# A change to a kernel

A Trainium2 kernel in raw Bass. Each change is traced through the code before it is run; then its result is given, and at the end why.

## The inputs

From the reference program:

~~~python
D_MODEL = 1024
BATCH = 1
SEQ = 1024
DEPTH = 1
DEC_BATCH = 8
DEC_SEQ = 8
PAST_LEN = 1024
PAGE_SIZE = 128
HG_HEADS = 4
HG_DK = 128
HG_DV = 128
HG_KW = HG_HEADS * HG_DK
HG_WIDTH = HG_HEADS * HG_DV
HG_CHUNK = 32
FOX_HEADS = 8
FOX_DH = 64
FOX_WIDTH = FOX_HEADS * FOX_DH
Q_BLOCK = 128
D_FF = 4 * D_MODEL
N_BRANCH = 2
N_MOD = 6
RMS_EPS = 1e-6
SPLIT_SIZES = (HG_KW, HG_KW, HG_WIDTH, HG_WIDTH, FOX_WIDTH, FOX_WIDTH, FOX_WIDTH, FOX_HEADS, N_BRANCH * D_MODEL)
IN_COLS = sum(SPLIT_SIZES)
SPLIT_IDX = [int(i) for i in np.cumsum(SPLIT_SIZES)[:-1]]
kernel_name = "hybrid_hgrn2_fox_adaln_step"
_drawn_inputs = setup_inputs
def setup_inputs(seed: int = 0) -> dict:
    key = jax.random.key(seed)
    ks = jax.random.split(key, 32)
    f32 = jnp.float32
    def nrm(k, shape, scale):
        return jax.random.normal(k, shape, f32) * scale
    n_pages = PAST_LEN // PAGE_SIZE
    n_used = DEC_BATCH * n_pages
    n_phys = n_used + max(1, n_used // 4)
    page_table = jax.random.permutation(ks[0], n_phys)[:n_used].reshape(DEC_BATCH, n_pages).astype(jnp.int32)
    return {
        'x_prompt': nrm(ks[1], (BATCH, SEQ, D_MODEL), 1.0),
        'x_sample': nrm(ks[2], (DEC_BATCH, DEC_SEQ, D_MODEL), 1.0),
        'c_prompt': nrm(ks[3], (BATCH, D_MODEL), 1.0),
        'c_sample': nrm(ks[4], (DEC_BATCH, D_MODEL), 1.0),
        'cache_k': nrm(ks[5], (DEPTH, n_phys, PAGE_SIZE, FOX_HEADS, FOX_DH), 1.0),
        'cache_v': nrm(ks[6], (DEPTH, n_phys, PAGE_SIZE, FOX_HEADS, FOX_DH), 1.0),
        'cache_logf': jax.nn.log_sigmoid(2.0 + nrm(ks[7], (DEPTH, n_phys, PAGE_SIZE, FOX_HEADS), 1.0)),
        'state_hgrn': nrm(ks[8], (DEPTH, DEC_BATCH, HG_HEADS, HG_DK, HG_DV), 0.5),
        'page_table': page_table,
        'ada_w': nrm(ks[9], (DEPTH, D_MODEL, N_MOD * D_MODEL), 0.5 * D_MODEL ** -0.5),
        'ada_b': nrm(ks[10], (DEPTH, N_MOD * D_MODEL), 0.02),
        'norm_mix_pre': 1.0 + nrm(ks[11], (DEPTH, D_MODEL), 0.02),
        'norm_mix_post': 1.0 + nrm(ks[12], (DEPTH, D_MODEL), 0.02),
        'norm_mlp_pre': 1.0 + nrm(ks[13], (DEPTH, D_MODEL), 0.02),
        'norm_mlp_post': 1.0 + nrm(ks[14], (DEPTH, D_MODEL), 0.02),
        'w_in': nrm(ks[15], (DEPTH, D_MODEL, IN_COLS), D_MODEL ** -0.5),
        'hgrn_lower_bounds': nrm(ks[16], (DEPTH + 1, HG_KW), 0.1),
        'hgrn_onorm': 1.0 + nrm(ks[17], (DEPTH, HG_DV), 0.02),
        'fox_b_f': 2.0 + nrm(ks[18], (DEPTH, FOX_HEADS), 0.1),
        'w_br_h': nrm(ks[19], (DEPTH, HG_WIDTH, D_MODEL), HG_WIDTH ** -0.5),
        'w_br_f': nrm(ks[20], (DEPTH, FOX_WIDTH, D_MODEL), FOX_WIDTH ** -0.5),
        'w_out': nrm(ks[21], (DEPTH, D_MODEL, D_MODEL), D_MODEL ** -0.5),
        'w_mlp_up': nrm(ks[22], (DEPTH, D_MODEL, D_FF), D_MODEL ** -0.5),
        'w_mlp_down': nrm(ks[23], (DEPTH, D_FF, D_MODEL), D_FF ** -0.5),
    }
def setup_inputs(seed=0):
    import zlib
    import numpy as np
    out = dict(_drawn_inputs(seed))
    spreads = {}
    factors = {'norm_mix_pre': 2.936,
     'norm_mix_post': 62.491,
     'norm_mlp_pre': 80.337,
     'norm_mlp_post': 113.319,
     'hgrn_onorm': 23.368,
     'cache_v': 2.953,
     'cache_logf': 64.0,
     'cache_k': 3.017}
    for name, (base, spread) in spreads.items():
        noise = np.random.default_rng([zlib.crc32(name.encode()), seed]).standard_normal(out[name].shape)
        drawn = base * np.exp(spread * noise) if base else spread * noise
        out[name] = __import__('jax').numpy.asarray(drawn.astype(out[name].dtype))
    for name, factor in factors.items():
        out[name] = (out[name] * factor).astype(out[name].dtype)
    return out
~~~

## The kernel

This version passes the check below. Parts that the changes do not touch are left out, as marked.

~~~python
from contextlib import ExitStack
import concourse.bass as bass
from concourse import mybir
F32 = mybir.dt.float32
F32R = mybir.dt.float32r
BF16 = mybir.dt.bfloat16
I32 = mybir.dt.int32
ALU = mybir.AluOpType
ACT = mybir.ActivationFunctionType
AX = mybir.AxisListType.X
P = 128
NEG = -1e30
EPS = 1e-6
HG_CHUNK = 32
def build_layer(nc, x_prompt, x_sample, c_prompt, c_sample, cache_k, cache_v, cache_logf, state_hgrn, page_table,
# ... lines 16 to 24 left out
    NT = L // P
# ... lines 26 to 38 left out
    HS = TS // 4
    NHB = FF // (8 * P)
# ... lines 41 to 62 left out
    yp_v = y_prompt[0].rearrange("(t p) n -> p t n", p=P)
    ys_v = y_sample.rearrange("b l n -> (b l) n")
# ... lines 65 to 71 left out
    with ExitStack() as ctx:
# ... lines 73 to 128 left out
        def cut_r(at, n, rows=P):
# ... lines 130 to 157 left out
        x_landed = [sem(f"x_landed{i}") for i in range(NT // 2)]
# ... lines 159 to 189 left out
        y_ready, y_sq, y_rstd, x1_ready, x1_sq, x1_rstd, rows_calc, rows_tr, rows_stored, rows_landed = map(
            sem, ("y_ready", "y_sq", "y_rstd", "x1_ready", "x1_sq", "x1_rstd", "rows_calc", "rows_tr", "rows_stored",
                  "rows_landed"))
        x_stored = [sem(f"x_stored{i}") for i in range(3)]
        h2_scaled, h2_raw, h2_hi, pool_zeroed, hg_prep = map(
            sem, ("h2_scaled", "h2_raw", "h2_hi", "pool_zeroed", "hg_prep"))
        fin_scaled, fin_stored, fin_sample, fin_eps, merged_split = map(
            sem, ("fin_scaled", "fin_stored", "fin_sample", "fin_eps", "merged_split"))
        mw_landed = [sem(f"mw_landed{i}") for i in range(2)]
        mw_summed, mw_hi, mw_lo, prod_done, act_cp, fin_first, dve_read, y_added = map(
            sem, ("mw_summed", "mw_hi", "mw_lo", "prod_done", "act_cp", "fin_first", "dve_read", "y_added"))
# ... lines 201 to 206 left out
        def phase_end(eng, me, k, wait=True):
# ... lines 208 to 328 left out
        def words(at, *shape, rows=P, home=regions):
            n = 1
            for x in shape:
                n *= x
            i = max(j for j in range(len(regions)) if CUTS[j] <= at)
            assert at + n <= CUTS[i + 1]
            v = home[i][0:rows, at - CUTS[i]:at - CUTS[i] + n]
            if len(shape) == 2:
                v = v.rearrange("p (a b) -> p a b", b=shape[1])
            if len(shape) == 3:
                v = v.rearrange("p (a b c) -> p a b c", b=shape[1], c=shape[2])
            return v
        def words_r(at, *shape):
            return words(at, *shape, home=regions_r)
        def token_spread(v):
            return v.rearrange("p (j c) -> p j c", c=H)
        def tokens_of(v, s):
# ... lines 346 to 350 left out
            return v.rearrange(spread, c=H)[..., H - HS:H]
# ... lines 352 to 355 left out
            return merged[:, d, 0:L].rearrange("p (j c) -> p j c", c=2 * P), merged[:, d, L:T]
        def merged_tile(low, k, s):
            if ORDER[s] == NT:
                return merged_samples[low][:, k, :]
            return tokens_of((h_lo if low else h_hi)[:, k, :], s)
        mw_raw = [words(17408, 2, 8, P), words(27752, 2, 8, P)]
        RING = 4
        RING_AT = [19456, 20480, 21504, 22528]
        ring_hi = [words_r(at, 4, P) for at in RING_AT]
        ring_lo = [words_r(at + 512, 4, P) for at in RING_AT]
        w_sum = [words(at, 4, P) for at in (26632, 27144, 51688, 52200)]
        yT = words(29800, 4, 4, H)
        post2_T = words(29800, P, rows=KD * NC)
        u_new = words(34152, 8, H)
        job_copy = [words(23680 + 4 * H * i, 4, H) for i in range(2)]
        job_u2 = [words(25856 + H * i, H) for i in range(2)]
        C12, C11, C22, C21 = range(4)
        CELL = {(0, 0): C11, (0, 1): C12, (1, 0): C21, (1, 1): C22}
        U_AT = [36456 + 14 * H * k for k in range(4)]
        ut_h = [words_r(at, 4, H) for at in U_AT]
        ut_l = [words_r(at + 4 * H, 4, H) for at in U_AT]
        ub_h = [words_r(at + 8 * H, 3, H) for at in U_AT]
        ub_l = [words_r(at + 11 * H, 3, H) for at in U_AT]
        NQ = 16 * NHB
        NF = 5
        def job_list():
            yield "U", 0, 0, 0
            for g in range(2):
                for b in range(NHB):
                    for p in range(1, 4):
                        yield "U", g, b, p
                    if b < NHB - 1:
                        yield "U", g, b + 1, 0
                    elif g == 0:
                        yield "U", 1, 0, 0
                    for p in range(4):
                        yield "D", g, b, p
        JOBS = list(job_list())
        assert len(JOBS) == NQ
        def up_count(g, b, p):
            return 16 * g + 4 * b + p
        STEPS = [4 if kind == "U" else 7 for kind, g, b, p in JOBS]
        FIRST = [sum(STEPS[0:q]) for q in range(NQ + 1)]
        PRODUCTS = [(q, i) for q in range(NQ) for i in range(STEPS[q])]
        DOWN_NO = [sum(kind == "D" for kind, g, b, p in JOBS[0:q]) for q in range(NQ + 1)]
        EVICTED = [(q, i) for q in range(NQ) for i in range(4 if JOBS[q][0] == "U" else 7)]
        FIRST_BANK = FIRST
        def block_end(e):
            return FIRST[JOBS.index(("D", e // 16, e // 4 % 4, 3)) + 1]
        def finished_in(q):
            if q and JOBS[q - 1][0] == "U" and q - 1 != LAST_UP and JOBS[q][0] == "U":
                return JOBS[q - 1]
            if q > 4 and JOBS[q - 1][0] == "D" and JOBS[q][0] == "U":
                return JOBS[q - 5]
            return None
        LAST_UP = max(q for q in range(NQ) if JOBS[q][0] == "U")
        def act_evictions(q):
            return 4 * (q - DOWN_NO[q]) + DOWN_NO[q]
        def job_bank(m):
            return bank((4, 5, 2, 3, 0, 1)[m % 6], 0, H)
        def weight_of(n):
            q, i = PRODUCTS[n]
            raw = mw_raw[q % 2]
            if JOBS[q][0] == "U":
                return raw[:, i // 2, 4 * (i % 2):4 * (i % 2) + 4, :]
            return (raw[:, 0, 0:4, :], w_sum[0], w_sum[1], raw[:, 0, 4:8, :], w_sum[2], w_sum[3], raw[:, 1, 4:8, :])[i]
        A_DONE = JOBS.index(("D", 0, NHB - 1, 3)) + 1
        FIN_AT = [FIRST[A_DONE] + 2 * f for f in range(NF)]
        FIN_BANK = [[6, 6, 6, 6, 6], [6, 4, 2, 0, 6]]
        fin_tok = [[words(at, 1024, rows=P if f < 4 else 2 * HS)
                    for f, at in enumerate((U_AT[2], 23680, 23680 + 4 * H, 26632, 51688))],
# ... lines 427 to 432 stand in the diff
        def fin_psum(g, f):
            at = 512 * FIN_BANK[g][f]
            return psum[0:fin_rows(f), at:at + 1024]
        def pt_column(e, kb):
            low = (e // 2 + 1) // 2
            return 2048 + P * kb if kb < low else 2560 + P * (kb - low)
        def score_span(a):
            n = P * (a // 2 + 1)
            return 1024 * (a % 2) + (0 if n <= 512 else 512 - n // 2), n
        def by_batch(ap):
            return ap.rearrange("p (b l) -> p b l", l=LS)
        def per_batch(v, d):
            return v[:, d, 1:NC].unsqueeze(2).broadcast_to([P, NB, LS])
        block = ctx.enter_context(nc.Block())
        @block.sync
        def _(sp):
            sp.dma_start(c_rows[0:KD, :], c_prompt[0].rearrange("(k p) -> k p", p=P)).then_inc(c_landed, 16)
            sp.dma_start(c_rows[KD:NC * KD, :], c_sample.rearrange("b (k p) -> (b k) p", p=P)).then_inc(c_landed, 16)
            for t in range(0, NT, 2):
                sp.dma_start(xall[:, t, :], xp_v[:, t, :]).then_inc(x_landed[t // 2], 16)
            sp.sem_inc(raw_landed[0], 16)
            def load_ada(k):
                sp.dma_start(ada_ring[k % 6], ada_v[:, k, 0:2048]).then_inc(ada_landed[k % 6], 16)
            def load(n, slot, src, width=P):
                if not (isinstance(n, int) and n < 2):
                    sp.wait_ge(w_lo_ready, n - 1)
                    if not isinstance(n, int):
                        past_waits(sp, "sp")
                sp.dma_start(w_raw[:, slot, :].rearrange("p (k n) -> p k n", n=width), src)\
                    .then_inc(raw_landed[slot], 16)
            for k in range(4):
                load_ada(k)
            load(U_FOX, U_FOX % 2, w_in_v[:, :, O_FK:O_FK + P])
            for k in range(4, KD):
                if k >= 6:
                    sp.wait_ge(ada_used, k - 5)
                load_ada(k)
            for g in range(G):
                for j, off in enumerate((O_FK, O_FQ, O_FV)):
                    if g or j:
                        n, slot, _ = number(U_FOX, 0, 0, 3 * g + j)
                        load(n, slot, w_in_v[:, :, off + P * g:off + P * g + P])
            def load_heads(first, last):
                for i in range(first, last):
                    h, off = i // 4, (O_HF, O_HQ, O_HI, O_HG)[i % 4]
                    load(U_HG + i, (U_HG + i) % 2, w_in_v[:, :, off + P * h:off + P * h + P])
            def load_page(page, dst, src, landed, t):
                sp.dma_start(dst[:, t, :], src[bass.ds(page[t], 1), :, :].rearrange("a p n -> p (a n)"))\
                    .then_inc(landed[t // (NPG // 2)], 16)
            def load_pages(page, dst, src, landed, part):
                for t in range(NPG // 2 * part, NPG // 2 * part + NPG // 2):
                    load_page(page, dst, src, landed, t)
            def page_numbers(b):
                return [sp.value_load(pages[0:1, bass.ds(b * NPG + g, 1)], min_val=0, max_val=NPHYS - 1)
                        for g in range(NPG)]
            load_heads(0, 2)
            sp.wait_ge(pages_landed, 16)
            page = page_numbers(0)
            sp.wait_ge(qk_split, G)
            sp.wait_ge(new_stashed, G)
            sp.wait_ge(tok_copied, 6 * G)
            for t in range(6):
                load_page(page, sK, ck_v, sk_landed, t)
            sp.dma_start(k_sample[0].rearrange("b l h d -> (b l) (h d)"), k_new_tok[:, :]).then_inc(rows_stored, 16)
            sp.dma_start(v_sample[0].rearrange("b l h d -> (b l) (h d)"), v_new[:, :]).then_inc(rows_stored, 16)
            sp.wait_ge(lf_out_copied, 1)
            sp.dma_start(logf_prompt[0, 0].rearrange("(t p) h -> p t h", p=P),
                         lf_out[:, 0:NT * FH].rearrange("p (t h) -> p t h", h=FH)).then_inc(rows_stored, 16)
            sp.dma_start(logf_sample[0].rearrange("b l h -> (b l) h"), lf_out[0:TS, NT * FH:NT * FH + FH])\
                .then_inc(rows_stored, 16)
            sp.wait_ge(pv_done, NT * G)
# ... lines 504 to 511 left out
                load_pages(page, sK, ck_v, sk_landed, part)
            with sp.Fori(1, NB - 1) as b:
                page = page_numbers(b + 1)
                for part in range(2):
                    sp.wait_ge(sk_tr, 8 * b + (4 * part + 4))
                    past_waits(sp, "sp")
                    load_pages(page, sK, ck_v, sk_landed, part)
            load_heads(2, 4 * HH)
            with sp.Fori(0, KD // 2) as it:
                for dd in range(2):
                    for j in range(2):
                        n, slot, _ = number(U_MG, 4, it, 2 * dd + j)
                        load(n, slot, w_in_v[:, :, bass.ds((2 * it + dd) * P + (O_MG + j * D), P)])
            def load_out(k):
                load(U_OUT + k, (U_OUT + k) % 2, w_out_v[:, k:k + 1, :], width=1024)
            def load_x(s):
                src = xs_v if ORDER[s] == NT else xp_v[:, ORDER[s], :]
                sp.dma_start(x_tok[s % 3][0:token_rows(s), :], src).then_inc(x_landed[s % 3], 16)
            def load_rows(v, row_p, row_s, landed):
                sp.dma_start(row_p.rearrange("p (d x) -> p d x", x=P),
                             rows_of[0, v].unsqueeze(0).broadcast_to([P, KD, P])).then_inc(landed, 16)
                for b in range(NB):
                    sp.dma_start(row_s[LS * b:LS * b + LS, :].rearrange("p (d x) -> p d x", x=P),
                                 rows_of[1 + b, v].unsqueeze(0).broadcast_to([LS, KD, P])).then_inc(landed, 16)
            for k in range(4):
                load_out(k)
            for e in order:
                sp.wait_ge(done_of[e], 5)
            for s in range(3):
                load_x(s)
            load_out(4)
            sp.wait_ge(rows_stored, 64 + 16)
            for v in range(3):
                load_rows(v, rows_p[v], rows_s[v], rows_landed)
                load_out(5 + v)
            def load_weights(q):
                kind, g, b, p = JOBS[q]
                if q >= 2:
                    sp.wait_ge(mw_lo, FIRST[q - 1])
                for half in (1, 0):
                    if kind == "U":
                        at = P * (8 * b + 4 * half + p)
                        src = w_up_v[:, :, at:at + P]
                    else:
                        at = P * (4 * half + p)
                        src = w_dn_v[:, 8 * b:8 * b + 8, at:at + P]
                    sp.dma_start(mw_raw[q % 2][:, half, :, :], src).then_inc(mw_landed[q % 2], 16)
            def load_post2(g):
                sp.dma_start(post2_p[g].rearrange("p (d x) -> p d x", x=P),
                             rows_of[0, 3].unsqueeze(0).broadcast_to([P, KD, P])).then_inc(rows_landed, 16)
                for i in range(NB // 2):
                    sp.dma_start(post2_s[g][LS * i:LS * i + LS, :].rearrange("p (d x) -> p d x", x=P),
                                 rows_of[1 + 4 * g + i, 3].unsqueeze(0).broadcast_to([LS, KD, P]))\
                        .then_inc(rows_landed, 16)
            sp.wait_ge(w_lo_ready, U_OUT + KD)
            load_weights(0)
            for s in range(NT + 1):
                r = token_rows(s)
                if s == NT:
                    sp.wait_ge(y_ready, NT + 1)
                    load_weights(1)
                sp.wait_ge(x1_ready, s + 1)
                sp.dma_start(yp_v[:, ORDER[s], :] if r == P else ys_v, x_tok[s % 3][0:r, :]).then_inc(x_stored[s % 3], 16)
                if s + 3 < NT + 1:
                    sp.wait_ge(x_stored[s % 3], 16 * (s // 3 + 1))
                    sp.wait_ge(h2_scaled, s + 1)
                    load_x(s + 3)
            for q in range(2, NQ):
                load_weights(q)
                if q == A_DONE + 1:
                    sp.wait_ge(rows_stored, 64 + 32)
                    sp.wait_ge(prod_done, FIRST[A_DONE])
# ... lines 584 to 590 stand in the diff
            pool.drain()
            pool.affine_select(out=ident[:, :], in_=ident[:, :], compare_op=ALU.not_equal, fill=1.0, base=0,
                               pattern=[[-1, P]], channel_multiplier=1)
            pool.drain().then_inc(consts, 1)
            pool.memset(causal_neg[:, :], 0.0)
            pool.memset(ones[:, :], 1.0)
            pool.memset(tile_mask[:, :], 1.0)
            pool.memset(chunk_mask_s[:, :], 1.0)
            pool.memset(batch_mask[:, :], 1.0)
            pool.memset(new_neg_room[:, :], NEG)
            pool.memset(not_after[:, :, :], 1.0)
            pool.memset(pick_cols[:, :], 0.0)
            pool.memset(neg_pick_s[:, :], 0.0)
            pool.memset(half[:, :], -0.5)
            pool.drain()
            pool.affine_select(out=causal_neg[:, :], in_=causal_neg[:, :], compare_op=ALU.is_ge, fill=NEG, base=0,
                               pattern=[[-1, P]], channel_multiplier=1)
            def keep(ap, base, pattern, mul, fill):
                pool.affine_select(out=ap, in_=ap, compare_op=ALU.is_ge, fill=fill, base=base, pattern=pattern,
                                   channel_multiplier=mul)
            def chunks_only(ap, n, c):
                v = ap.rearrange("p (a b) -> p a b", b=c)
                keep(ap, 0, [[1, n]], -1, 0.0)
                pool.drain()
                keep(v, 0, [[-c, n // c], [0, c]], 1, 0.0)
                pool.drain()
            keep(tile_mask[:, :], 0, [[1, P]], -1, 0.0)
            chunks_only(chunk_mask_s[:, :], TS, LS)
            keep(batch_mask[:, :], 0, [[-LS, NB]], 1, 0.0)
            pool.drain()
            keep(batch_mask[:, :], LS - 1, [[LS, NB]], -1, 0.0)
            for part in range(4):
                pool.affine_select(out=pick_cols[:, :], in_=pick_cols[:, :], compare_op=ALU.not_equal, fill=-1.0,
                                   base=-32 * part, pattern=[[-1, FH + 2]], channel_multiplier=1)
                pool.drain()
            for b in range(NB):
                pool.affine_select(out=neg_pick_s[:, :].rearrange("p (g j q) -> p g j q", j=4, q=LS),
                                   in_=neg_pick_s[:, :].rearrange("p (g j q) -> p g j q", j=4, q=LS),
                                   compare_op=ALU.not_equal, fill=-1.0, base=-FH * b,
                                   pattern=[[-2, G], [-1, 4], [0, LS]], channel_multiplier=1)
                pool.drain()
            keep(not_after[:, :, :], 0, [[0, P // LS], [1, LS]], -1, 0.0)
            pool.tensor_copy(ident_b[:, :], ident[:, :])
            pool.drain().then_inc(consts, 1)
            pool.dma_start(pages[:, :], page_table.rearrange("(a b) g -> a (b g)", a=1)).then_inc(pages_landed, 16)
            pool.wait_ge(x_norm, 2)
            nc.gpsimd.tensor_tensor(stat[:, :], stat[:, :], half[:, :], ALU.pow).then_inc(x_norm, 1)
            phase_end(pool, "pool", 1)
            pool.memset(scan_ones, 1.0).then_inc(pool_zeroed, 1)
            for head in range(2):
                other = slice(64 * (1 - head), 64 * (1 - head) + 64)
                pool.memset(k_bias[head][other, :].bitcast(F32), 0.0)
            pool.drain().then_inc(pool_zeroed, 1)
            pool.wait_ge(pages_landed, 16)
            pool.wait_ge(lf_ready, 1)
            for b in range(NB):
                pool.dma_start(d_past[FH * b:FH * b + FH, PAST:PAST + LS], lf_T[:, L + LS * b:L + LS * b + LS])\
                    .then_inc(lf_new_moved, 16)
            def pick_heads(g):
                for head in range(2):
                    other = slice(64 * (1 - head), 64 * (1 - head) + 64)
                    pool.tensor_copy(q_pick[head][other, :],
                                     pick_cols[other, bass.ds(2 * g + head, 1)].broadcast_to([64, L]))
                pool.drain().then_inc(pick_set, 1)
            pool.wait_ge(lf_ready, 2)
            pick_heads(0)
            with pool.Fori(0, G // 2) as it:
                for gg in range(2):
                    g = 2 * it + gg
                    pool.wait_ge(acc_read, 6 * it + (U_FOX + 3 * gg + 3))
                    pool.tensor_copy(q_new[:, bass.ds(g, 1), :].rearrange("p a b -> p (a b)"), fqT[:, L:T])
# ... lines 662 to 737 left out
                pool.dma_start(v[:, HH:HH + G, :], w_bf_v[:, :, bass.ds(d * P, P)]).then_inc(br_landed[slot], 16)
            load_br(0, 0)
            load_br(1, 1)
            pool.memset(c_wide, 0.0)
            pool.drain()
            pool.tensor_copy(c_wide[:, :, 0:NC], c_act[:, :].rearrange("p (c k) -> p k c", k=KD)).then_inc(c_spread, 1)
            for i in range(4 * KD):
                if i >= 2:
                    pool.wait_ge(ada_used, KD + i - 1)
                k, at = 2 * (i % 4), P * NM1 + 512 * (i // 4)
                pool.dma_start(ada_rest[i % 2], ada_v[:, k:k + 2, at:at + 512]).then_inc(ada_rest_landed[i % 2], 16)
                d = (i - 5) // 4
                if i % 4 == 1 and 0 <= d < KD - 2:
                    pool.wait_ge(br_ready, 2 * d + 2)
                    load_br(d + 2, d % 2)
            phase_end(pool, "pool", 5)
            def rstd(cell, done):
                nc.gpsimd.tensor_scalar(cell, cell, EPS, None, ALU.add)
                pool.drain()
                nc.gpsimd.tensor_tensor(cell, cell, half[0:cell.shape[0], 0:1], ALU.pow).then_inc(done, 1)
            def y_scale(s):
                pool.wait_ge(y_sq, s + 1)
                rstd(stat[0:token_rows(s), s:s + 1], y_rstd)
            def x1_scale(s):
                pool.wait_ge(x1_sq, s + 1)
                rstd(stat2[0:token_rows(s), s:s + 1], x1_rstd)
            def add_shift(s):
                r = token_rows(s)
                pool.wait_ge(h2_scaled, s + 1)
                nc.gpsimd.tensor_add(y_tok[s % 3][0:r, :], y_tok[s % 3][0:r, :],
                                     (rows_p if r == P else rows_s)[2][0:r, :])
                pool.drain().then_inc(h2_raw, 1)
            pool.wait_ge(rows_landed, 16 * 3 * (NB + 1))
            for s in range(4):
                y_scale(s)
            for s in range(3):
                x1_scale(s)
            for s in range(3):
                add_shift(s)
            y_scale(4)
            for s in range(3, NT + 1):
                x1_scale(s)
                if s < NT:
                    add_shift(s)
                if s != 4 and s + (2 if s == 3 else 1) <= NT:
                    y_scale(s + (2 if s == 3 else 1))
            def sample_columns(g):
                pool.wait_ge(y_added, 4 * NHB * (g + 1))
                for (upper, half), cell in CELL.items():
                    pool.tensor_copy(y_samples[:, 4 * upper:4 * upper + 4, half, :], yT[:, :, cell, H - HS:H])
                pool.drain().then_inc(fin_sample, 1)
            def fin_scale(g, f):
                pool.wait_ge(y_sq, NT + 1 + NF * g + f + 1)
                cell = stat[0:fin_rows(f), f:f + 1]
                nc.gpsimd.tensor_scalar(cell, cell, EPS, None, ALU.add).then_inc(fin_eps, 1)
                pool.wait_ge(fin_eps, NF * g + f + 1)
                nc.gpsimd.tensor_tensor(cell, cell, half[0:fin_rows(f), 0:1], ALU.pow).then_inc(y_rstd, 1)
            def fin_store(g, f):
                pool.wait_ge(fin_scaled, NF * g + f + 1)
                dst = yp_v[:, 4 * g + f, :] if f < 4 else ys_v[2 * HS * g:2 * HS * (g + 1), :]
                pool.dma_start(dst, fin_tok[g][f], accum_op=ALU.add)\
                    .then_inc(fin_first if g == 0 and f == 0 else fin_stored, 16)
            for i in range(3):
                pool.wait_ge(x_stored[i], 16 * (NT + 1) // 3)
            sample_columns(0)
            for f in range(NF):
                fin_scale(0, f)
                fin_store(0, f)
            sample_columns(1)
            fin_scale(1, 0)
            fin_scale(1, 1)
# ... lines 809 to 816 stand in the diff
            def hi(base, per, it, j):
                n, slot, landed = number(base, per, it, j)
                split_hi(act, n, slot, landed)
            for t in range(1, NT, 2):
                act.dma_start(xall[:, t, :], xp_v[:, t, :]).then_inc(x_landed[t // 2], 16)
            act.dma_start(xs_tile, xs_v).then_inc(xs_landed, 16)
            def rows(at, n, src):
                act.dma_start(vec_rows[at:at + n, :], src).then_inc(vecs_landed, 16)
            rows(V_AB, NM, ada_b[0].rearrange("(k p) -> k p", p=P))
            rows(V_N1, KD, norm_mix_pre[0].rearrange("(k p) -> k p", p=P))
            rows(V_P1, KD, norm_mix_post[0].rearrange("(k p) -> k p", p=P))
            rows(V_N2, KD, norm_mlp_pre[0].rearrange("(k p) -> k p", p=P))
            rows(V_P2, KD, norm_mlp_post[0].rearrange("(k p) -> k p", p=P))
            rows(V_ON, 1, hgrn_onorm)
            rows(V_L0, 2 * HH, hgrn_lower_bounds[0:2].rearrange("r (h p) -> (r h) p", p=P))
            act.dma_start(fox_b[:, :], fox_b_f.rearrange("a h -> h a")).then_inc(vecs_landed, 16)
            act.dma_start(ff_w, w_in_v[:, :, O_FF:O_FF + FH]).then_inc(vecs_landed, 16)
            act.sem_inc(w_hi_ready, 1)
            act.wait_ge(dve_consts_ready, 1)
            act.wait_ge(vecs_tr, 1)
            ACTIVATE(c_act[:, :], bank(7, 0, NC * KD), ACT.Silu)
            ACTIVATE(c_pad[:, :, 0:NC], bank(7, 0, NC * KD).rearrange("p (c k) -> p k c", k=KD), ACT.Silu)
            act.drain().then_inc(c_ready, 1)
            for t in range(NT):
                if t % 2 == 0:
                    act.wait_ge(x_landed[t // 2], 32)
                ACTIVATE(junk, xall[:, t, :], ACT.Square, accum_out=stat[:, t:t + 1])
                act.drain()
            act.wait_ge(xs_landed, 16)
            ACTIVATE(junk[0:TS, :], xs_tile, ACT.Square, accum_out=stat[0:TS, NT:NT + 1])
            act.drain().then_inc(x_norm, 1)
            for t in range(NT):
                if t == 4:
                    act.wait_ge(vecs_tr, 2)
                    ACTIVATE(vec[:, :], bank(6, 0, NV), ACT.Copy).then_inc(vecs_copied, 1)
                act.wait_ge(h_tr, t + 1)
                ACTIVATE(x_cols[:, :, P * t:P * t + P], psum[:, 1024 + 1024 * (t % 2):2048 + 1024 * (t % 2)]
                         .rearrange("p (k c) -> p k c", c=P), ACT.Copy).then_inc(h_copied, 1)
            split_hi(act, 1, 1, 16, slot_free=True)
            act.wait_ge(ada_used, KD)
            ACTIVATE(mod_rows, bank(0), ACT.Copy).then_inc(mod_step, 1)
            act.wait_ge(mod_step, 3)
            for d in range(KD):
                ACTIVATE(h_hi[:, d, 0:L], x_cols[:, d, 0:L], ACT.Identity, scale=pre1[:, d, 0:1],
                         bias=mod[:, d, 0:1]).then_inc(h_raw, 1)
                if d == 0:
                    act.wait_ge(hs_step, 2)
                    ACTIVATE(h_hi[:, :, L:T], junk[:, 0:KD * TS].rearrange("p (d t) -> p d t", t=TS), ACT.Copy)\
                        .then_inc(hs_step, 1)
            split_hi(act, 2, 0, 32, slot_free=True)
            ACTIVATE(lb[:, :], lb_diff[:, :], ACT.Sigmoid)
            ACTIVATE(omlb[:, :], lb_diff[:, :], ACT.Sigmoid, scale=-1.0)
            phase_end(act, "act", 1)
            act.wait_ge(unit_done, 1)
            for c in range(4):
                ACTIVATE(lf_T[:, FFT * c:FFT * c + FFT], bank(7, 0, FFT)[32 * c:32 * c + FH, :], ACT.Copy)
            act.drain().then_inc(acc_read, 1)
            def log_forget():
                ACTIVATE(lf_a, lf_T, ACT.Abs, bias=fox_b[:, 0:1])
                act.drain()
                ACTIVATE(lf_a, lf_a, ACT.Exp, scale=-1.0)
                act.drain()
                ACTIVATE(lf_a, lf_a, ACT.Ln, bias=1.0)
                act.drain().then_inc(lf_ln, 1)
            def rows_copy(g, i):
                act.wait_ge(r_spread, NT * g + i + 1)
                if i >= 2:
                    act.wait_ge(o_copied, NT * g + i)
                ACTIVATE(r_rows[i % 2], bank(7, 0, P), ACT.Copy).then_inc(r_copied, 1)
            def heads(it, first=False):
                for gg in range(2):
# ... lines 888 to 1030 left out
            def x1_squares(s):
                r = token_rows(s)
                token_squares(s, x_tok[s % 3][0:r, :], x1_ready, stat2[0:r, s:s + 1], x1_sq)
            def high_part(s):
                act.wait_ge(h_tr, NT + s + 1)
                src = h2_cols(s)
                if ORDER[s] == NT:
                    src = src.rearrange("p k (j c) -> p k j c", c=HS)
# ... lines 1039 to 1077 left out
            def up_high(job, top):
# ... lines 1079 to 1084 left out
                if e >= 16 and b == 0 and p == 3:
                    act.wait_ge(fin_scaled, NF)
                if e == 1:
                    for i in range(3):
                        act.wait_ge(x_stored[i], 16 * (NT + 1) // 3)
# ... lines 1090 to 1096 left out
            def copy_out(q):
                d = DOWN_NO[q]
                act.wait_ge(prod_done, FIRST[q] + 1)
                if d >= 2:
                    act.wait_ge(y_added, d - 1)
                if d == 16:
                    act.wait_ge(fin_stored, 16 * (NF - 1))
                ACTIVATE(job_copy[d % 2][:, C11, :], job_bank(FIRST_BANK[q]), ACT.Copy).then_inc(act_cp, 1)
            def relu_out(q, tile):
                _, g, b, p = JOBS[q]
                act.wait_ge(prod_done, FIRST[q] + 2 * tile + 2)
# ... lines 1108 to 1117 left out
            def fin_squares(g, f):
                act.wait_ge(y_ready, NT + 1 + NF * g + f + 1)
                r = fin_rows(f)
                ACTIVATE(fin_tok[g][f], fin_psum(g, f), ACT.Square, scale=1.0 / 32.0, accum_out=stat[0:r, f:f + 1])
# ... lines 1122 to 1149 left out
            for f in range(NF):
                fin_squares(1, f)
        @block.vector
        def _(dve):
# ... lines 1154 to 1519 left out
            def add_x(s):
                r = token_rows(s)
                dve.wait_ge(x_landed[s % 3], 16 * (s // 3 + 3))
                v.tensor_add(x_tok[s % 3][0:r, :], x_tok[s % 3][0:r, :], y_tok[s % 3][0:r, :])
                dve.drain().then_inc(x1_ready, 1)
# ... lines 1525 to 1530 left out
            def low_part(s):
                dve.wait_ge(h2_hi, s + 1)
                src = h2_cols(s)
                if ORDER[s] == NT:
                    src = src.rearrange("p k (j c) -> p k j c", c=HS)
                v.tensor_sub(tokens_of(h_lo, s), src, tokens_of(h_hi, s).bitcast(F32)).then_inc(h_split, 1)
            def weight_sum(q, j):
                raw = mw_raw[q % 2]
                dve.wait_ge(mw_landed[q % 2], 32 * (q // 2 + 1))
                if DOWN_NO[q]:
                    before = max(r for r in range(q) if JOBS[r][0] == "D")
                    dve.wait_ge(mw_lo, FIRST[before] + (1, 2, 4, 5)[j] + 1)
                if DOWN_NO[q] == 16 and j == 0:
                    dve.wait_ge(fin_stored, 16 * (NF - 1))
# ... lines 1545 to 1550 left out
            def weight_low(n):
                dve.wait_ge(mw_hi, n + 1)
                v.tensor_sub(ring_lo[n % RING], weight_of(n), ring_hi[n % RING].bitcast(F32)).then_inc(mw_lo, 1)
# ... lines 1554 to 1602 left out
                    dve.wait_ge(u_combined, 4 * e + (1, 3)[part - 2])
                dst, x, y = ((4, 0, 1), (5, 2, 0), (6, 2, 4), (7, 3, 6))[part]
                v.tensor_sub(u_new[:, dst, :], u_new[:, x, :], u_new[:, y, :]).then_inc(u_combined, 1)
            def output(q, i):
                kind, g, b, p = JOBS[q]
                d = DOWN_NO[q]
                n, cells, u2 = FIRST[q], job_copy[d % 2], job_u2[d % 2]
                out = yT[:, p, :, :] if b == 0 else cells
                dve.wait_ge(prod_done, n + i + 1)
                if i == 2:
                    dve.wait_ge(act_cp, act_evictions(q) + 1)
                    if b == 0 and p == 0:
                        if g:
                            dve.wait_ge(y_ready, NT + 1 + NF)
                        else:
                            dve.wait_ge(rows_stored, 64 + 32)
                    v.tensor_add(u2, cells[:, C11, :], job_bank(n + 2)).then_inc(dve_read, 1)
                if i == 3:
                    v.tensor_add(out[:, C11, :], cells[:, C11, :], job_bank(n + 3)).then_inc(dve_read, 1)
                    dve.wait_ge(dve_read, 8 * d + 1)
                    v.tensor_add(cells[:, C12, :], u2, job_bank(n + 1)).then_inc(dve_read, 1)
                if i == 4:
                    v.tensor_add(cells[:, C21, :], u2, job_bank(n + 4)).then_inc(dve_read, 1)
                if i == 5:
                    dve.wait_ge(dve_read, 8 * d + 3)
                    v.tensor_add(out[:, C12, :], cells[:, C12, :], job_bank(n + 5)).then_inc(dve_read, 1)
                    dve.wait_ge(dve_read, 8 * d + 4)
                    v.tensor_add(out[:, C22, :], cells[:, C21, :], job_bank(n + 1)).then_inc(dve_read, 1)
                if i == 6:
                    v.tensor_add(out[:, C21, :], cells[:, C21, :], job_bank(n + 6)).then_inc(dve_read, 1)
                    dve.drain().then_inc(dve_read, 1)
                    if b:
                        v.tensor_add(yT[:, p, :, :], yT[:, p, :, :], cells).then_inc(y_added, 1)
                    else:
                        dve.sem_inc(y_added, 1)
            def fin_tile(g, f):
                dve.wait_ge(rows_landed, 16 * (3 * (NB + 1) + (1 + NB // 2) * (g + 1)))
                dve.wait_ge(y_rstd, NT + 1 + NF * g + f + 1)
                r = fin_rows(f)
                v.scalar_tensor_tensor(fin_tok[g][f], fin_psum(g, f), stat[0:r, f:f + 1],
                                       (post2_p if f < 4 else post2_s)[g], ALU.mult, ALU.mult)
                dve.drain().then_inc(fin_scaled, 1)
            for n, (q, i) in enumerate(PRODUCTS):
                up, p = JOBS[q][0] == "U", JOBS[q][3]
                if i == 0 and finished_in(q):
                    if JOBS[q - 1][0] == "U":
                        for part in range(4):
                            combine(JOBS[q - 1], part)
                    up_low(finished_in(q), False)
                    up_low(finished_in(q), True)
                if not up and i >= 2:
                    output(q, i)
                if not up and p == 3 and q - 4 != LAST_UP and i in (1, 2, 3, 4):
                    combine(JOBS[q - 4], i - 1)
                at = (0, 1, 2, 3) if up else (0, 1, 3, 4)
                if i in at and q + 1 < NQ and JOBS[q + 1][0] == "D":
                    weight_sum(q + 1, at.index(i))
                if q == LAST_UP and i == 3:
                    for part in range(4):
                        combine(JOBS[q], part)
                if n - 1 in FIN_AT:
                    fin_tile(0, FIN_AT.index(n - 1))
                if n + RING < len(PRODUCTS):
                    weight_low(n + RING)
                if q == LAST_UP and i == 3:
                    up_low(JOBS[q], False)
                    up_low(JOBS[q], True)
                if n == 0:
                    x1_normed(8)
                    v.tensor_add(y_tok[2], y_tok[2], rows_p[2])
                    dve.drain().then_inc(h2_raw, 1)
                if n == 1:
# ... lines 1675 to 1680 stand in the diff
            c_cols = c_act[:, :].rearrange("p (c k) -> p k c", k=KD)
            pe.wait_ge(consts, 1)
            pe.wait_ge(c_landed, 32)
            tr(bank(7, 0, NC * KD), c_rows[:, :], ident[0:NC * KD, 0:NC * KD]).then_inc(vecs_tr, 1)
            pe.wait_ge(c_ready, 1)
            def mod_tile(k):
                pe.wait_ge(ada_landed[k % 6], 16 * (k // 6) + 16)
                for c in range(4):
                    last = mm(bank(0)[32 * c:32 * c + 32, :], c_pad[:, k, :], ada_ring[k % 6][:, 512 * c:512 * c + 512],
                              start=(k == 0), stop=(k == KD - 1))
                last.then_inc(ada_used, 1)
            def x_tile(t):
                pe.wait_ge(x_scaled, t + 1)
                if t >= 2:
                    pe.wait_ge(h_copied, t - 1)
                for d in range(KD):
                    last = tr(psum[:, 1024 + 1024 * (t % 2) + P * d:1024 + 1024 * (t % 2) + P * d + P],
                              xall[:, t, P * d:P * d + P], ident[:, :])
                last.then_inc(h_tr, 1)
            mod_tile(0)
            mod_tile(1)
            x_tile(0)
            x_tile(1)
            mod_tile(2)
            x_tile(2)
            x_tile(3)
            pe.wait_ge(consts, 2)
            pe.wait_ge(vecs_landed, 16 * 9)
            tr(bank(6, P, P + LS), not_after[:, :, :].rearrange("p h q -> p (h q)"), ident[0:LS, 0:LS])
            tr(bank(6, 0, NV), vec_rows[:, :], ident[0:NV, 0:NV])
            pe.drain().then_inc(vecs_tr, 1)
            x_tile(4)
            mod_tile(3)
            for t in (5, 6, 7):
                x_tile(t)
            pe.wait_ge(x_scaled, NT + 1)
            for d in range(KD):
                last = tr(bank(1, TS * d, TS * d + TS), xs_tile[:, P * d:P * d + P], ident[0:TS, 0:TS])
            last.then_inc(hs_step, 1)
            for k in range(4, KD):
                mod_tile(k)
            pe.wait_ge(mod_step, 1)
            for m in range(4):
                last = tr(bank(2, P * m, P * m + P), mod_rows[:, P * m:P * m + P], ident[:, :])
            last.then_inc(mod_step, 1)
            pe.wait_ge(w_hi_ready, U_FOX + 1)
            pe.wait_ge(w_lo_ready, U_FOX + 1)
            for d in range(KD):
                pe.wait_ge(h_split, d + 1)
                for c in range(4):
                    last = mm(bank(7, 0, FFT)[32 * c:32 * c + FH, :], ff_w[:, d, :],
                              h_f32[d % 3][:, FFT * c:FFT * c + FFT], start=(d == 0), stop=(d == KD - 1))
                last.then_inc(*((ff_used, 1) if d < KD - 1 else (unit_done, 1)))
                last = channel_tile(U_FOX % 2, U_FOX % 2, d)
            last.then_inc(unit_done, 1)
            phase_end(pe, "pe", 1)
            def heads(it, first=False):
                for gg in range(2):
                    g = 2 * it + gg
                    def four(src, dst, first):
                        for t in range(4):
                            last = tr(bank(dst, P * t, P * t + P), src[:, P * (first + t):P * (first + t) + P],
                                      ident[:, :])
                        last.then_inc(tok_tr, 1)
                    def scores(a):
                        j, i = a % 2, a // 2
                        at, n = score_span(a)
                        pieces = [(0, n)] if n <= 512 else [(0, n // 2), (n // 2, n)]
                        queries = slice(P * i, P * i + P)
                        if a >= 2:
                            pe.wait_ge(probs_ready, 16 * g + a - 1)
# ... lines 1752 to 2107 left out
            def up_product(n):
# ... lines 2109 to 2111 left out
                pe.wait_ge(mw_lo, n + 1)
# ... lines 2113 to 2133 left out
            def down_product(n):
# ... lines 2135 to 2137 left out
                for j in range(early if i == 0 else 0):
                    pe.wait_ge(mw_lo, n + j + 1)
                    bank_free(FIRST_BANK[q] + j)
                    down_steps(n + j, 0, 3)
                if i >= early:
                    pe.wait_ge(mw_lo, n + 1)
# ... lines 2144 to 2147 left out
            def fin_transposed(g, f):
# ... lines 2149 to 2153 left out
                if g == 1 and f == 4:
                    pe.wait_ge(fin_scaled, NF + 1)
# ... lines 2156 to 2183 left out
            for f in range(NF):
# ... lines 2185 to 2208 left out
~~~

## The check

Each version is built for the chip and then run in the instruction-level simulator with its race detector on. The run must end, and the outputs must be finite and agree with the reference within bounds. A version can fail by a data race, a semaphore race, a deadlock, NaN or inf, wrong values, a read of memory that it has not written, or a refusal by the build. The simulator fills memory that was never written with NaN and refuses most reads of bytes that still belong to an earlier tile.

## Change 1, to the kernel above

~~~diff
--- before.py
+++ after.py
@@ -427,6 +427,7 @@
                    [words(U_AT[0] + 1024 * f, 1024, rows=P if f < 4 else 2 * HS) for f in range(NF)]]
         post2_p = [words(U_AT[3], 1024), words(17408, 1024)]
         post2_s = [words(U_AT[3] + 1024, 1024, rows=2 * HS), words(18432, 1024, rows=2 * HS)]
+        x1_last = {3: words(27752, 1024), 4: words(28776, 1024, rows=2 * HS)}
         y_samples = words(52712, KD, 2, HS)
         def fin_rows(f):
             return P if f < 4 else 2 * HS
@@ -584,7 +585,19 @@
                     load_post2(0)
             sp.wait_ge(mw_lo, FIRST[NQ - 1])
             load_post2(1)
-            sp.wait_ge(fin_stored, 16 * (2 * NF - 1))
+            def rows_out(g, f):
+                return yp_v[:, 4 * g + f, :] if f < 4 else ys_v[2 * HS * g:2 * HS * (g + 1), :]
+            for i in range(3):
+                sp.wait_ge(x_stored[i], 16 * (NT + 1) // 3)
+            sp.wait_ge(mw_lo, FIRST[NQ])
+            for f in (3, 4):
+                sp.dma_start(x1_last[f], rows_out(1, f)).then_inc(x_landed[3], 16)
+            for f in (3, 4):
+                sp.wait_ge(x1_ready, NT + 1 + f - 2)
+                sp.dma_start(rows_out(1, f), fin_tok[1][f]).then_inc(x_stored[f - 3], 16)
+            for i in range(2):
+                sp.wait_ge(x_stored[i], 16 * (NT + 1) // 3 + 16)
+            sp.wait_ge(fin_stored, 16 * (2 * NF - 3))
         @block.gpsimd
         def _(pool):
             pool.memset(ident[:, :], 0.0)
@@ -809,8 +822,6 @@
             for f in range(2, NF):
                 fin_scale(1, f)
                 fin_store(1, f - 2)
-            for f in range(NF - 2, NF):
-                fin_store(1, f)
         @block.scalar
         def _(act):
             copy, ACTIVATE = nc.scalar.copy, nc.scalar.activation
@@ -1675,6 +1686,10 @@
                     low_part(8)
             for f in range(NF):
                 fin_tile(1, f)
+                if f >= 3:
+                    dve.wait_ge(x_landed[3], 32 + 32)
+                    v.tensor_add(fin_tok[1][f], fin_tok[1][f], x1_last[f])
+                    dve.drain().then_inc(x1_ready, 1)
         @block.tensor
         def _(pe):
             mm, tr = nc.tensor.matmul, nc.tensor.transpose
~~~

### Trace

1. Hunks in order.
- Layout: new dict `x1_last`, with views at words 27752 (128 rows) and 28776 (32 rows), 1024 words each.
- SP tail: `rows_out`; three `x_stored` waits, a `mw_lo` wait, two loads from the outputs on `x_landed[3]`, two `x1_ready` waits, two stores on `x_stored[0]` and `x_stored[1]`, final waits. The `fin_stored` count goes from 2*NF-1 to 2*NF-3.
- Pool: the last two `fin_store(1, f)` calls, f = 3 and 4, are removed.
- DVE tail: for f >= 3 a wait, an in-place add on `fin_tok[1][f]`, a drain and an `x1_ready` increment.

2. Constants. L = 1024 gives NT = 8. TS = 64 gives HS = 16, so 2*HS = 32. T = 1088 is spread over four groups, so H = 272. NHB = 4, NQ = 64, NF = 5. `16 * (NT + 1) // 3` is 144 // 3 = 48.

3. What lives at 27752..29800? `mw_raw[1] = words(27752, 2, 8, P)` covers 2048 words, which is exactly the two new views. Since `words` asserts that range inside one region, both new views pass the same assertion. The neighbours are `w_sum[1]`, ending at 27144 + 512 = 27656, and `yT`, starting at 29800. `fin_tok[0][3]` covers 26632..27656. `fin_tok[1][4]` is at 40552 and `post2_p[1]`/`post2_s[1]` are at 17408..19456 in `mw_raw[0]`. Nothing printed overlaps except `mw_raw[1]`.

4. Is `mw_raw[1]` finished when SP overwrites it? Odd jobs use it, and the last is q = 63, ("D", 1, 3, 3). Its DVE readers are `weight_sum(63, j)` and `weight_low(n)` for its products; the last, i = 6, reads `raw[:, 1, 4:8, :]`. ScalarE's high split precedes each low part, since `dve.wait_ge(mw_hi, n + 1)` stands in front of it. `weight_low` increments `mw_lo` once per product, FIRST[64] in all. SP waits `sp.wait_ge(mw_lo, FIRST[NQ])`, the full count, so it covers every reader. This extends the pattern of `load_weights(q)`, which waits FIRST[q - 1] for the release of job q-2: put q = 65 and it is FIRST[64]. The wait is reachable, because the last product on PE needs `mw_lo` at n + 1 = FIRST[64] too. The earlier DMA into that buffer landed before the `weight_sum` and splits that waited on `mw_landed`.

5. Do the loads read the right DRAM bytes after they are written? The row store is `sp.dma_start(yp_v[:, ORDER[s], :] ..., x_tok[s % 3][0:r, :]).then_inc(x_stored[s % 3], 16)` for s = 0..8, three per semaphore, so 48 each means all landed. SP waits 48 on all three before the loads. The Trainium skill's "DMA: Bandwidth & Descriptors" says queue order does not order dependent DMAs and the full semaphore count does; here the wait supplies it. `rows_out(1, 3)` is tile 7, and `rows_out(1, 4)` is sample rows 32..63, the same destinations that `fin_store` formed. Pool's accumulating stores for g = 0 and for (1, 0..2) touch tiles 0..6 and sample rows 0..31, so they are disjoint.

6. `x_landed[3]`. It exists, since the list has NT // 2 = 4 entries. At the start SP's t = 6 and ScalarE's t = 7 give 32. Later `load_x` uses only indices s % 3, 0 to 2. The two new loads bring it to 64, and DVE waits 32 + 32 = 64 for both tiles, so two DMAs sharing one semaphore cannot satisfy the wait early. The early ScalarE wait of 32 precedes all of this by the whole kernel's dependency chain.

7. `x1_ready`. `add_x` increments it nine times. The new drains make 10 and 11. SP waits NT + 1 + f - 2: 10 for f = 3, 11 for f = 4. The old waits stop at 9, so none is met by the new increments.

8. `x_stored`. The new stores take [0] and [1] from 48 to 64, and SP waits 48 + 16 = 64. Pool's and ScalarE's waits for 48 cannot be confused, as the new increments are issued only after SP has seen 48 on each. The third semaphore has no new store and needs no wait.

9. `fin_stored`. For g = 0, f = 0 goes to `fin_first`, so f = 1..4 give 4. For g = 1, Pool's loop f = 2, 3, 4 stores 0, 1, 2, giving 3. The total is 7, and 2*NF - 3 = 7, so the last wait is met exactly. Waits for `16 * (NF - 1)` = 64 need only g = 0's four. A consumer of `fin_first` is not printed; its increment is unchanged.

10. What did the removed stores carry? Their waits were `fin_scaled` 9 and 10, ordering the store after the scaling. The replacement order is `x1_ready`, incremented after both the scaling and the add. `fin_scaled` still counts, so PE's `pe.wait_ge(fin_scaled, NF + 1)` is met at f = 0.

11. The DVE add. `fin_tile(1, f)` writes `fin_tok[1][f]` and then runs `dve.drain().then_inc(fin_scaled, 1)`. Is that enough for the same-engine read that follows? The Trainium skill's "PSUM — Partial Sum Buffer" says a drain instruction waits for the engine to go fully idle; the explicit drain stands between them. The add has two fp32 SBUF inputs, both at start partition 0, so the quadrant rule of the Trainium skill's "VectorE: DVE Perf Modes" is not touched. Shapes are [128, 1024] for f = 3 and [32, 1024] for f = 4 in all three operands. Exact in-place output is elementwise at the same addresses. A second drain precedes the `x1_ready` increment, so SP's store reads landed bytes.

12. Earlier writers of `fin_tok[1][f]`: ScalarE's Square junk, which precedes `y_sq`, then Pool's `y_rstd`, then `fin_tile`. That chain is unaltered. The final stores read fp32 tiles to fp32 outputs with no cast and no accumulate, legal on SP.

13. DRAM order of load against store. The store of tile 7 follows `x1_ready` 10, which follows DVE's wait of 64 on the loads. So both loads have finished before either store overwrites its source.

14. Can it stall? At f = 3 DVE waits for loads that SP issues after `load_post2(1)`, `x_stored` at 48 and `mw_lo` at FIRST[64]. DVE produced the last `mw_lo` in its product loop, before the tail. SP issues both loads before its first `x1_ready` wait, so no cycle arises there. Pool at that point needs `fin_scaled` at most 8 (f = 2), already given before DVE's new wait, and `fin_scale(1, 4)` precedes `fin_store(1, 2)`. `fin_tile(1, 4)` then has its `y_rstd`. PE and ScalarE for f = 4 depend on `fin_scaled` 6, before the new wait.

15. Values: x1 plus the scaled branch, one fp32 add in DVE instead of one in the DMA, on the same rows. No difference of substance.

16. Weighing. No fault was found. The riskiest new access is the load of `x1_last[3]` over `mw_raw[1]`, closed by `sp.wait_ge(mw_lo, FIRST[NQ])`; next is the read of the outputs, closed by the three `x_stored` waits. Left-out lines could hold another user of `x_landed[3]` or of that region, though nothing printed suggests it. The forecast is that the version passes.

Verdict before the run: it passes the check (chance of passing: 90 in 100).

### Result

The version passed the check. It also gave the right result on a Trainium2 chip.

## Why change 1 passed

A near version failed with a semaphore race:

~~~text
SemaphoreRace: SP (I-896) increments semaphore 233:fin_stored from 112 to 128 and is not ordered after Pool (I-22227)'s wait for it >= 112, which can be met by Pool (I-2551) (incremented it to 80), Pool (I-2557) (incremented it to 96), Pool (I-2563) (incremented it to 112) and also by Pool (I-2557) (incremented it to 96), Pool (I-2563) (incremented it to 112) and this update: on hardware the wait may pass after either.
~~~

From that version to this one:

~~~diff
--- before.py
+++ after.py
@@ -595,6 +595,8 @@
             for f in (3, 4):
                 sp.wait_ge(x1_ready, NT + 1 + f - 2)
-                sp.dma_start(rows_out(1, f), fin_tok[1][f]).then_inc(fin_stored, 16)
-            sp.wait_ge(fin_stored, 16 * (2 * NF - 1))
+                sp.dma_start(rows_out(1, f), fin_tok[1][f]).then_inc(x_stored[f - 3], 16)
+            for i in range(2):
+                sp.wait_ge(x_stored[i], 16 * (NT + 1) // 3 + 16)
+            sp.wait_ge(fin_stored, 16 * (2 * NF - 3))
         @block.gpsimd
         def _(pool):
~~~

The change moves two last stores from Pool to SP (the removed `for f in range(NF - 2, NF)` loop), so the sharpest risk is which semaphore counts them.

In this version SP's stores use `.then_inc(x_stored[f - 3], 16)`. Printed increments of `fin_stored` then come from Pool alone: four for g = 0, `fin_first` taking f = 0, and three for g = 1, 16 * 7 = 112. That equals `sp.wait_ge(fin_stored, 16 * (2 * NF - 3))`. On `x_stored[0]` and `[1]`, SP has already waited for 48 before it adds 16, so waits for 48 have been met by the row stores.

The near version put the same two stores on `fin_stored`. Its message names an SP update from 112 to 128 and a Pool wait for >= 112. That wait could be met by Pool's I-2551, I-2557 and I-2563, or by two of them plus SP's store, while I-2551 has not landed. `x1_ready` orders SP after the DVE add, not after Pool's wait, nor after the increments of I-2551, I-2557 and I-2563.

The Pool wait is in no printed line; the builder likely adds it. The rule is from the message: an increment not ordered after a wait must not be able to stand in for one which the wait counts.

The trace in hindsight. Steps 8 and 9 decided it: 8 shows SP had seen 48 before adding to `x_stored`, and 9 recounts 4 + 3 = 7 increments, 16 * 7 = 112. Neither asks what an SP increment on `fin_stored` would have done, so the near version's fault is closed by the count but not named. Step 4 rests on left-out lines for the first `RING` low parts; steps 7 and 9 take it from the printed lines that nothing else increments `x1_ready` or `fin_stored`. The simulator's pass settles these doubts for the simulator, and the chip's right result for that run. The Pool wait for 112 remains unprinted.

To carry over. When DMA stores move to another engine, check each semaphore they increment for waits that the new increment could satisfy in place of an unlanded store; count them on a semaphore which the new engine's own stores already increment, as `x_stored` here, once that engine has waited for every increment which the semaphore's earlier waits count.
